# A change to a kernel

A Trainium2 kernel in Tile for eight cores. Each change is traced through the code before it is run; then its result is given, and at the end why.

## The inputs

From the reference program:

~~~python
D_MODEL = 1024
BATCH = 1
SEQ = 1024
DEPTH = 1
HG_HEADS = 4
HG_DK = 128
HG_DV = 128
HG_CHUNK = 64
HG_QK_WIDTH = HG_HEADS * HG_DK
HG_V_WIDTH = HG_HEADS * HG_DV
ATT_Q_HEADS = 8
ATT_KV_HEADS = 2
ATT_GROUP = ATT_Q_HEADS // ATT_KV_HEADS
ATT_HEAD_DIM = 64
ATT_Q_WIDTH = ATT_Q_HEADS * ATT_HEAD_DIM
ATT_KV_WIDTH = ATT_KV_HEADS * ATT_HEAD_DIM
WINDOW = 128
ATT_BLOCK = 128
PROJ_SIZES = (HG_QK_WIDTH, HG_QK_WIDTH, HG_V_WIDTH, HG_V_WIDTH,
              ATT_Q_WIDTH, ATT_KV_WIDTH, ATT_KV_WIDTH, D_MODEL, D_MODEL)
PROJ_WIDTH = sum(PROJ_SIZES)
N_GROUPS = 4
EXPERTS_PER_GROUP = 8
N_EXPERTS = N_GROUPS * EXPERTS_PER_GROUP
TOP_K_IN_GROUP = 2
D_EXPERT = 512
MOE_BLOCK = 256
DN_ALPHA = (2.0 * DEPTH) ** 0.25
DN_BETA = (8.0 * DEPTH) ** -0.25
LN_EPS = 1e-5
RMS_EPS = 1e-6
NEG_INF = -1e30
kernel_name = "hybrid_hgrn2_swa_hiermoe_deepnorm"
_drawn_inputs = setup_float32
def setup_float32(seed: int = 0) -> dict:
    key = jax.random.key(0)
    ks = jax.random.split(key, 20)
    n = jax.random.normal
    f32 = jnp.float32
    L = DEPTH
    return {
        "x": n(ks[0], (BATCH, SEQ, D_MODEL), f32),
        "lb_logits": 0.1 * n(ks[1], (DEPTH + 1, HG_QK_WIDTH), f32),
        "w_in": n(ks[2], (L, D_MODEL, PROJ_WIDTH), f32) * D_MODEL ** -0.5,
        "hg_norm_w": 1.0 + 0.02 * n(ks[3], (L, HG_DV), f32),
        "sinks": 0.5 * n(ks[4], (L, ATT_Q_HEADS), f32),
        "w_branch_a": n(ks[5], (L, HG_V_WIDTH, D_MODEL), f32) * HG_V_WIDTH ** -0.5,
        "w_branch_b": n(ks[6], (L, ATT_Q_WIDTH, D_MODEL), f32) * ATT_Q_WIDTH ** -0.5,
        "w_out": n(ks[7], (L, D_MODEL, D_MODEL), f32) * (D_MODEL ** -0.5 * DN_BETA),
        "ln1_g": 1.0 + 0.02 * n(ks[8], (L, D_MODEL), f32),
        "ln1_b": 0.02 * n(ks[9], (L, D_MODEL), f32),
        "router_group_w": n(ks[10], (L, D_MODEL, N_GROUPS), f32) * D_MODEL ** -0.5,
        "router_group_b": 0.01 * n(ks[11], (L, N_GROUPS), f32),
        "router_expert_w": n(ks[12], (L, D_MODEL, N_EXPERTS), f32) * D_MODEL ** -0.5,
        "router_expert_b": 0.01 * n(ks[13], (L, N_EXPERTS), f32),
        "w_exp_gate": n(ks[14], (L, N_EXPERTS, D_MODEL, D_EXPERT), f32) * D_MODEL ** -0.5,
        "w_exp_up": n(ks[15], (L, N_EXPERTS, D_MODEL, D_EXPERT), f32) * D_MODEL ** -0.5,
        "w_exp_down": n(ks[16], (L, N_EXPERTS, D_EXPERT, D_MODEL), f32) * (D_EXPERT ** -0.5 * DN_BETA),
        "ln2_g": 1.0 + 0.02 * n(ks[17], (L, D_MODEL), f32),
        "ln2_b": 0.02 * n(ks[18], (L, D_MODEL), f32),
    }
def setup_float32(seed=0):
    import zlib
    import numpy as np
    out = dict(_drawn_inputs(seed))
    spreads = {}
    factors = {'lb_logits': 7.395,
     'hg_norm_w': 22.478,
     'sinks': 19.7,
     'router_group_b': 25.445,
     'router_expert_b': 5.706,
     'ln2_g': 8.265,
     'ln2_b': 8.349}
    for name, (base, spread) in spreads.items():
        noise = np.random.default_rng([zlib.crc32(name.encode()), seed]).standard_normal(out[name].shape)
        drawn = base * np.exp(spread * noise) if base else spread * noise
        out[name] = __import__('jax').numpy.asarray(drawn.astype(out[name].dtype))
    for name, factor in factors.items():
        out[name] = (out[name] * factor).astype(out[name].dtype)
    return out
def setup_inputs():
    return {k: jnp.asarray(v).astype(jnp.bfloat16) for k, v in setup_float32(0).items()}
~~~

## The kernel

This version passes the check below. Parts that the changes do not touch are left out, as marked.

~~~python
import ml_dtypes
import numpy as np
import concourse.bass as bass
from concourse import mybir
from concourse.replica_groups import CoreAddress, get_dma_mask_from_physical, logical_to_physical_core_id
ACT = mybir.ActivationFunctionType
ALU = mybir.AluOpType
AX = mybir.AxisListType
BF = mybir.dt.bfloat16
F32 = mybir.dt.float32
I32 = mybir.dt.int32
U32 = mybir.dt.uint32
U16 = mybir.dt.uint16
GROUP = [list(range(8))]
ALPHA = 2.0 ** 0.25
O_HQ, O_HF, O_HI, O_HG, O_AQ, O_AK, O_AV, O_GA = 0, 512, 1024, 1536, 2048, 2560, 2688, 2816
NEG = -1e30
CAP = 128
def input_shard_spec():
    e = ("core_a", "core_b", "hbm")
    return {
        "w_exp_gate": (None, e, None, None),
        "w_exp_up": (None, e, None, None),
        "w_exp_down": (None, e, None, None),
    }
def _constants():
    b16 = ml_dtypes.bfloat16
    t = np.arange(128)
    ident = np.eye(128)
    csuf = (t[:, None] > t[None, :]).astype(np.float64)
    before = (t[:, None] < t[None, :]).astype(np.float64)
    ones = np.ones((128, 128))
    iota = np.broadcast_to(t[None, :] + 1.0, (128, 128))
    small = np.concatenate([ident, csuf, before, ones, ones / 128.0, iota, before + ident], 1)
    msk = np.zeros((8, 128, 128))
    for i in range(7):
        m = 64 >> i
        for a in range(128):
            base = a // (2 * m) * 2 * m
            if a >= base + m:
                msk[i, base : base + m, a] = 1
    msk[7] = ident
    msk = msk.transpose(1, 0, 2).reshape(128, 1024)
    dist = t[:, None] + 128 - np.arange(256)[None, :]
    ok = (dist >= 0) & (dist < 128)
    al = np.zeros((2, 4, 128, 2, 256))
    for f in range(2):
        for h in range(4):
            for j in range(2):
                s = 2.0 ** (-(2 * h + j + 1))
                v = ok if f else ok & (np.arange(256) >= 128)[None, :]
                al[f, h, :, j] = np.where(v, -s * dist, NEG)
    vc = np.zeros((128, 8, 4, 5))
    vc[..., 0] = t[:, None, None]
    vc[..., 1] = 128.0 * np.arange(8)[None, :, None]
    vc[..., 4] = 1.0
    flag = np.zeros((8, 128, 1), np.float32)
    flag[4:] = 1.0
    trash = (1024.0 + t)[:, None].astype(np.float32)
    return dict(
        small=small.astype(b16),
        msk=msk.astype(np.uint16),
        al=al.reshape(8, 128, 512).astype(b16),
        vc=vc.reshape(128, 160).astype(b16),
        flag=flag,
        trash=trash,
    )
def kernel(tc, ins, outs):
    nc = tc.nc
    V, S, P, T, SP = nc.vector, nc.scalar, nc.gpsimd, nc.tensor, nc.sync
    out = outs[0]
    K = {k: nc.inline_tensor(np.ascontiguousarray(v), name="cst_" + k) for k, v in _constants().items()}
# ... lines 73 to 77 left out
    S.preload_act_table_set("natural_log_exp_and_others")
    def rows(ap):
        return ap.rearrange("(k p) f -> p k f", p=128)
    def tt(out, a, b, op, eng=None):
        (eng or V).tensor_tensor(out=out, in0=a, in1=b, op=op)
    def mm(o, l, r, start, stop):
        T.matmul(o, lhsT=l, rhs=r, start=start, stop=stop)
    blk = tc.block(schedule_with_timeline_sim=True)
    with (
        tc.sbuf_pool(name="keep", bufs=1) as kp,
        tc.psum_pool(name="ps", bufs=1) as pp,
        tc.tile_pool(name="dr", bufs=1, space=bass.MemoryType.DRAM) as dp,
    ):
        blk.__enter__()
        def bank(dt=F32, tag="g"):
            return pp.tile([128, 512 if dt == F32 else 1024], dt, name="bank", tag="bank_" + tag, bufs=dict(g=2, h=3, l=2, t=1)[tag])
        small = kp.tile([128, 896], BF, name="small")
        SP.dma_start(out=small[:], in_=K["small"][:])
        ident, csuf, before = small[:, 0:128], small[:, 128:256], small[:, 256:384]
        ones, mean, iota, upto = small[:, 384:512], small[:, 512:640], small[:, 640:768], small[:, 768:896]
        wts = {}
        def expert_tiles(pool, es):
            for e in es:
                t = pool.tile([128, 3, 4096], BF, name=f"we{e}")
                expert_views(e, t, 0, 0)
        def expert_views(e, t, j0, i0):
            for i in range(i0, t.shape[1]):
                a = t[:, i, :].rearrange("p (a b) -> p a b", a=4 if j0 + i == 2 else 8)
                wts[e, j0 + i] = (t, i, a)
        def expert_loads(e, js=(0, 1, 2), after=None):
            for j in js:
                t, i, a = wts[e, j]
                if after is not None:
                    P.tensor_copy(out=t[0:1, i, 0:1], in_=after[0:1, 0:1])
                SP.dma_start(out=a, in_=rows(ins["w_exp_" + ("gate", "up", "down")[j]][0, e]))
        expert_tiles(kp, (0, 1))
        expert_views(2, kp.tile([128, 2, 4096], BF, name="we2"), 0, 0)
        x1d = dp.tile([1024, 1024], BF, name="x1d")
        part = dp.tile([1152, 1024], BF, name="part")
        wr = kp.tile([128, 8, 36], BF, name="wr")
        br = kp.tile([1, 36], BF, name="br")
        vc = kp.tile([128, 8, 4, 5], BF, name="vc")
        trash = kp.tile([128, 1], F32, name="trash")
        x1 = kp.tile([128, 1024], BF, name="x1")
        zero = kp.tile([128, 2, 512], BF, name="zero")
        eps = kp.tile([128, 2], F32, name="eps")
        V.memset(eps[:, 0:1], 1e-6)
        V.memset(eps[:, 1:2], 1e-5)
        lnp = kp.tile([128, 2, 1024], BF, name="lnp")
        lnr = kp.tile([4, 1024], BF, name="lnr")
        V.memset(zero[:], 0.0)
        def warm(rhs, n, w=ident):
            p = bank(F32, "t")
            for i in range(n):
                mm(p[:, 0 : rhs.shape[1]], w, rhs, True, True)
        warm(zero[:, 0, :], 9, zero[:, 1, 0:128])
        def zero_part(a, n, after):
            if after is not None:
                P.tensor_scalar(out=zero[0:1, a % 2, 0:1], in0=after, scalar1=0.0, scalar2=None, op0=ALU.mult)
            SP.dma_start(
                out=part[a * 256 : (a + n) * 256, :].rearrange("(p a) (h f) -> p (a h) f", p=128, h=2),
                in_=zero[:, a % 2 : a % 2 + 1, :].to_broadcast([128, 4 * n, 512]),
            )
        def spread_ln(i0):
            for i in range(2):
                for h in range(2):
                    p = bank(F32, "t")
                    mm(p[:], ident[0:4, i0 + i : i0 + i + 1].to_broadcast([4, 128]), lnr[:, h * 512 : (h + 1) * 512], True, True)
                    S.copy(lnp[:, i, h * 512 : (h + 1) * 512], p[:])
        def split_scaled(src, hi, lo, after=None):
            for h in (slice(0, 512), slice(512, 1024)):
                if after is not None:
                    V.tensor_copy(out=hi[0:1, h.start : h.start + 1], in_=after)
                V.tensor_scalar(out=hi[:, h], in0=src[:, h], scalar1=ALPHA, scalar2=None, op0=ALU.mult)
                V.scalar_tensor_tensor(out=lo[:, h], in0=src[:, h], scalar=ALPHA, in1=hi[:, h], op0=ALU.mult, op1=ALU.subtract)
        def layer_norm(zs, st, g, b, o, pool, nm):
            W = 1024 // len(zs)
            mv = pool.tile([128, 2], F32, name="mv" + nm)
            rs = pool.tile([128, 2], F32, name="rs" + nm)
            u = pool.tile([128, W], F32, name="u" + nm)
            V.bn_aggr(out=mv[:], in_=st[:].rearrange("p a b -> p (a b)"))
            S.activation(out=rs[:, 0:1], in_=mv[:, 1:2], func=ACT.Sqrt, bias=eps[:, 1:2])
            V.scalar_tensor_tensor(out=u[:], in0=zs[0], scalar=mv[:, 0:1], in1=g[:, 0:W], op0=ALU.subtract, op1=ALU.mult)
            V.reciprocal(rs[:, 0:1], rs[:, 0:1])
            V.scalar_tensor_tensor(out=rs[:, 1:2], in0=mv[:, 0:1], scalar=-1.0, in1=rs[:, 0:1], op0=ALU.mult, op1=ALU.mult)
            V.scalar_tensor_tensor(out=o[:, 0:W], in0=u[:], scalar=rs[:, 0:1], in1=b[:, 0:W], op0=ALU.mult, op1=ALU.add)
            for i in range(1, len(zs)):
                h = slice(i * W, (i + 1) * W)
                S.activation(out=o[:, h], in_=zs[i], func=ACT.Identity, scale=rs[:, 0:1], bias=rs[:, 1:2])
                tt(o[:, h], o[:, h], g[:, h], ALU.mult)
                tt(o[:, h], o[:, h], b[:, h], ALU.add)
        late = tc.sbuf_pool(name="late", bufs=1, side="right", reuse_waits="tile")
        with tc.sbuf_pool(name="own", bufs=1) as ow:
            orc = ow.tile([128, 8, 64], BF, name="orc")
            arc = ow.tile([128, 8, 64], BF, name="arc")
            grc = ow.tile([128, 8, 4, 64], BF, name="grc")
            wba = ow.tile([128, 4, 1024], BF, name="wba")
            wbb = ow.tile([128, 4, 1024], BF, name="wbb")
            wo = ow.tile([128, 8, 1024], BF, name="wo")
            xr = ow.tile([128, 1024], BF, name="xr")
            with tc.sbuf_pool(name="mix", bufs=1, side="right") as mx:
                msk = mx.tile([128, 8, 128], U16, name="msk")
                xn = mx.tile([128, 5, 1024], BF, name="xn", tag="xnE")
                wA = mx.tile([128, 8, 320], BF, name="wA", tag="wAg")
                wB = mx.tile([128, 8, 512], BF, name="wB")
                wG = mx.tile([128, 8, 512], BF, name="wG")
                lbt = mx.tile([128, 2, 128], BF, name="lbt")
                alb = mx.tile([128, 2, 512], BF, name="alb")
                flag = mx.tile([128, 1], F32, name="flag")
                snk = mx.tile([128, 2], BF, name="snk")
                nw = mx.tile([128, 1], BF, name="nw")
                def col(o, n):
                    return rows(w_in[:, bass.ds(o, n)])
                SP.dma_start(out=xn[:, 0, :], in_=x[bass.ds(half * 512, 128), :])
# ... lines 192 to 206 left out
                SP.dma_start(out=xn[:, 4, :], in_=x[bass.ds(half * 384, 128), :])
                SP.dma_start(out=alb[:, 0, :], in_=K["al"][bass.ds(pid, 1)].rearrange("a p f -> (a p) f"))
                SP.dma_start(out=alb[:, 1, :], in_=K["al"][bass.ds(head + 4, 1)].rearrange("a p f -> (a p) f"))
                SP.dma_start(out=snk[:], in_=ins["sinks"][0, bass.ds(head * 2, 2)].partition_broadcast(128))
                SP.dma_start(out=flag[:], in_=K["flag"][bass.ds(pid, 1)].rearrange("a p f -> (a p) f"))
                SP.dma_start(out=nw[:], in_=ins["hg_norm_w"][:].rearrange("a p -> p a"), allow_slow_non_contiguous=True)
                SP.dma_start(out=wB[:, :, 128:256], in_=col(O_HG + head * 128, 128))
                SP.dma_start(out=wG[:], in_=col(O_GA + head * 512, 512))
# ... lines 215 to 217 left out
                xT = mx.tile([128, 8, 640], BF, name="xT")
                ef = mx.tile(F4, F32, name="ef", tag="ope", bufs=5)
                def transpose_x(c):
                    tp = bank(BF, "l")
                    for d in range(8):
                        T.transpose(tp[:, d * 128 : (d + 1) * 128], xn[:, c, d * 128 : (d + 1) * 128], ident)
                    o = xT[:, :, c * 128 : (c + 1) * 128]
                    i = tp[:].rearrange("p (a b) -> p a b", a=8)
                    V.tensor_copy(out=o, in_=i)
                pf = bank(F32, "h")
                for c in range(4):
                    transpose_x(c)
                    for d in range(8):
                        mm(pf[:, c * 128 : (c + 1) * 128], xT[:, d, c * 128 : (c + 1) * 128], wA[:, d, 0:128], d == 0, d == 7)
                S.activation(out=ef[:].rearrange("p a b -> p (a b)"), in_=pf[:], func=ACT.Exp, scale=-1.0)
                lb = mx.tile([128, 128], F32, name="lb")
                tt(lb[:], lbt[:, 1, :], lbt[:, 0, :], ALU.subtract)
                V.tensor_scalar(out=lb[:], in0=lb[:], scalar1=40.0, scalar2=None, op0=ALU.min)
                S.activation(out=lb[:], in_=lb[:], func=ACT.Exp)
                S.activation(out=lb[:], in_=lb[:], func=ACT.Ln, bias=1.0)
                S.activation(out=lb[:], in_=lb[:], func=ACT.Exp, scale=-1.0)
                V.tensor_scalar(out=ef[:], in0=ef[:], scalar1=1e18, scalar2=None, op0=ALU.min)
                le = mx.tile(F4, F32, name="le", tag="ope", bufs=5)
                lbb = lb[:].unsqueeze(1).to_broadcast(F4)
                a1 = mx.tile(F4, F32, name="a1", tag="ope", bufs=5)
                a2 = mx.tile(F4, F32, name="a2", tag="ope", bufs=5)
                hi = mx.tile(F4, BF, name="hi")
                lo = mx.tile(F4, BF, name="lo")
                kk = mx.tile(F4, BF, name="kk")
                S.activation(out=a1[:], in_=ef[:], func=ACT.Ln, bias=1.0)
                tt(le[:], ef[:], lbb, ALU.mult)
                S.activation(out=a2[:], in_=le[:], func=ACT.Ln, bias=1.0)
# ... lines 250 to 256 left out
                E = mx.tile([128, 8, 4, 128], BF, name="E", tag="xnE")
                dec = mx.tile([128, 4], F32, name="dec")
# ... lines 259 to 264 left out
                bs = mx.tile([128, 512], F32, name="bs")
                S.copy(bs[:], pd[:])
                S.activation(out=E[:, 7, :, :].rearrange("p c t -> p (c t)"), in_=pd[:], func=ACT.Exp)
                def decays(i):
                    m = 64 >> i
                    D = mx.tile([128, 512], F32, name="D", tag="ope", bufs=5)
                    bv, dv = (ap[:].rearrange("p (b w m) -> p b w m", w=2, m=m) for ap in (bs, D))
                    ref = bv[:, :, 0, m - 1 : m].to_broadcast([128, 256 // m, m])
                    tt(dv[:, :, 0, :], ref, bv[:, :, 0, :], ALU.subtract, P)
                    tt(dv[:, :, 1, :], bv[:, :, 1, :], ref, ALU.subtract)
                    S.activation(out=E[:, i, :, :].rearrange("p c t -> p (c t)"), in_=D[:], func=ACT.Exp)
                def proj(o, tag="g"):
                    p = bank(F32, tag)
                    for d in range(8):
                        mm(p[:], o[:, d, :], xT[:, d, 0:512], d == 0, d == 7)
                    return p
                def sigmoid(p, o=None):
                    e = mx.tile([128, 512], F32, name="sge", tag="ope", bufs=5)
                    S.activation(out=e[:], in_=p[:], func=ACT.Exp, scale=-1.0)
                    V.tensor_scalar(out=e[:], in0=e[:], scalar1=1e18, scalar2=None, op0=ALU.min)
                    S.activation(out=e[:], in_=e[:], func=ACT.Ln, bias=1.0)
                    S.activation(out=e[:] if o is None else o, in_=e[:] if o is None else e[:].rearrange("p (a b) -> p a b", a=8), func=ACT.Exp, scale=-1.0)
                    return e
                pq = proj(wB[:, :, 0:128])
                eq = sigmoid(pq)
                qs = mx.tile([128, 512], BF, name="qs")
                tt(qs[:], pq[:], eq[:], ALU.mult)
                vt = mx.tile([128, 4, 192], BF, name="vt")
# ... lines 293 to 300 left out
                ks = mx.tile(F4, BF, name="ks")
# ... lines 302 to 306 left out
                st = mx.tile(F4, F32, name="stt")
                fin = mx.tile([128, 128], BF, name="fin")
# ... lines 309 to 318 left out
                frc = mx.tile([128, 8, 128], BF, name="frc")
                with tc.collective(replica_groups=GROUP, shared_outs=[frc[:]], sems=1) as cc:
# ... lines 321 to 335 left out
                    expert_loads(0, (0,), after=fin[:])
                    cc.wait_inc(rv, n, acquire=[frc[:]])
                for i in (4, 5, 6, 0, 1, 2, 3):
                    decays(i)
# ... lines 340 to 342 left out
                kT = mx.tile([128, 512], BF, name="kTh")
                V.tensor_copy(out=kT[:], in_=pk[:, 0:512])
                sT = mx.tile(F4, BF, name="sT")
# ... lines 346 to 349 left out
                for i in (4, 5, 6, 0, 1, 2, 3):
                    m = 64 >> i
                    Z = mx.tile([128, 512], BF, name="Z", tag="Z", bufs=3)
                    def halves(ap, j):
                        return ap.rearrange("p (b w m) -> p b w m", w=2, m=m)[:, :, j, :]
                    Ei = E[:, i, :, :].rearrange("p c t -> p (c t)")
# ... lines 356 to 367 left out
                qB = mx.tile([128, 512], BF, name="qB")
                tt(qB[:], qs[:], E[:, 7, :, :].rearrange("p c t -> p (c t)"), ALU.mult)
                with tc.collective(replica_groups=GROUP, shared_outs=[orc[:], arc[:], grc[:]], sems=3) as cc:
                    incs = {}
                    def flat(t):
                        return t[:].rearrange("p r c t -> p r (c t)") if len(t.shape) == 4 else t[:]
                    def send(i, dst, src):
                        incs[i] = cc.remote_dma_broadcast_einops(
                            flat(dst), flat(src), remote_sem=cc.sems[i], rearrange="R p S f -> S p R f"
                        )
                    pg = proj(wB[:, :, 128:256])
                    eg = sigmoid(pg)
                    nwf = mx.tile([128, 1], F32, name="nwf")
                    V.tensor_copy(out=nwf[:], in_=nw[:])
                    gw_ = mx.tile([128, 512], BF, name="gw_")
                    V.scalar_tensor_tensor(out=gw_[:], in0=pg[:], scalar=nwf[:], in1=eg[:], op0=ALU.mult, op1=ALU.mult)
                    sin = mx.tile([128, 128], F32, name="sin")
# ... lines 385 to 392 left out
                    sb = mx.tile(F4, BF, name="sb")
# ... lines 394 to 405 left out
                    sq = mx.tile([128, 512], BF, name="sq")
# ... lines 407 to 409 left out
                    hsd = mx.tile([128, 8, 64], BF, name="hsd")
                    ot = mx.tile([128, 512], BF, name="ot")
                    tt(ot[:], po[:], gw_[:], ALU.mult)
                    rst = mx.tile([128, 512], F32, name="rst", tag="ope", bufs=5)
# ... lines 414 to 420 left out
                    zero_part(1, 1, hsd[0:1, 0, 0:1])
                    cc.wait_inc(cc.sems[0], incs[0], acquire=[orc[:]])
                    kTa = mx.tile([128, 640], BF, name="kTa")
                    qT = mx.tile([128, 2, 512], BF, name="qT")
# ... lines 425 to 436 left out
                    vh = mx.tile([128, 64], BF, name="vh")
# ... lines 438 to 441 left out
                    snf = mx.tile([128, 2], F32, name="snf")
# ... lines 443 to 446 left out
                    for u in range(2):
                        for j in range(2):
# ... lines 449 to 454 left out
                            sm = mx.tile([128, 4, 2], F32, name="sm", tag="sm", bufs=4)
# ... lines 456 to 459 left out
                            pr = mx.tile(A2, BF, name="pr", tag="pr", bufs=4)
# ... lines 461 to 470 left out
                    gsd = mx.tile([128, 8, 4, 64], BF, name="gsd", tag="wAg")
                    asd = mx.tile([128, 8, 64], BF, name="asd")
                    def gate(ct):
                        p = proj(wG[:, :, ct * 128 : (ct + 1) * 128], "gghh"[ct])
                        e = mx.tile([128, 512], F32, name="sge", tag="ope", bufs=5)
                        S.activation(out=e[:], in_=p[:], func=ACT.Tanh, scale=0.5)
                        V.tensor_scalar(
                            out=gsd[:, :, ct, :], in0=e[:].rearrange("p (a b) -> p a b", a=8), scalar1=0.5, scalar2=0.5, op0=ALU.mult, op1=ALU.add
                        )
                    def values(u):
                        pv = bank(F32, "l")
                        for j in range(2):
                            r = slice(j * 64, j * 64 + 64)
                            pr = prs[u, j]
                            tpp = bank(BF, "t" if j else "h")
                            for q in range(4):
                                T.transpose(tpp[:, q * 128 : (q + 1) * 128], pr[:, q // 2, (q % 2) * 128 : (q % 2) * 128 + 128], ident)
                            pT = mx.tile([128, 4, 128], BF, name="pT", tag="pT", bufs=2)
                            V.tensor_copy(out=pT[:].rearrange("p a b -> p (a b)"), in_=tpp[:, 0:512])
                            for w in range(2):
                                for b in range(2):
                                    i = 2 * u + w + b
                                    vk = vh[:] if i == 0 else vt[:, i - 1, 128:192]
                                    mm(pv[r, w * 128 : (w + 1) * 128], vk, pT[:, w * 2 + b, :], b == 0, b == 1)
                        S.copy(asd[:, 4 * u : 4 * u + 4, :], pv[:, 0:256].rearrange("p (a b) -> p a b", a=4))
                    gate(0)
                    gate(1)
# ... lines 498 to 507 left out
                    ps = {}
                    def branch(br_, w, o):
                        ov = o[:].rearrange("p (f h) t -> p h f t", f=2)
                        for b in range(2):
                            p = bank(F32, "h" if br_ == 0 else "l")
                            for c in range(4):
                                j = b * 4 + c
                                for k in range(4):
                                    mm(p[:, c * 128 : (c + 1) * 128], w[:, k, j * 128 : (j + 1) * 128], ov[:, k], k == 0, k == 3)
                            ps[br_, b] = p[:].rearrange("p (c f t) -> p c f t", c=4, f=2)
                    branch(0, wba, orc)
                    for i, t in ((2, grc), (1, arc)):
                        cc.wait_inc(cc.sems[i], incs[i], acquire=[t[:]])
            lt = late.__enter__()
            expert_tiles(lt, (3,))
            expert_views(2, lt.tile([128, 1, 4096], BF, name="wd2"), 2, 0)
            lw = lt
            mT = lw.tile([128, 8, 128], BF, name="mT")
            tmp = lw.tile([128, 2, 4, 128], BF, name="tmp")
            tm2 = lw.tile([128, 2, 4, 128], BF, name="tm2")
            gv = grc[:].rearrange("p (f h) c t -> p h c f t", f=2)
            def v4(ap):
                return ap.rearrange("p c (f t) -> p c f t", f=2)
            zp = [bank() for i in range(2)]
            for i in range(2):
                mm(zp[i][:], ident, x1[:, i * 512 : (i + 1) * 512], True, False)
                mm(zp[i][:], ident, xr[:, i * 512 : (i + 1) * 512], False, False)
            branch(1, wbb, arc)
            for b in range(2):
# ... lines 537 to 540 left out
            for b in range(2):
                for i in range(2):
                    for j in range(4 * b, 4 * b + 4):
                        mm(zp[i][:], mT[:, j, :], wo[:, j, i * 512 : (i + 1) * 512], False, j == 7)
            warm(mT[:, 0:4, :].rearrange("p a b -> p (a b)"), 12)
            st = lw.tile([128, 2, 6], F32, name="st")
            for i in range(2):
                V.bn_stats(out=st[:, i, :], in_=zp[i][:])
            layer_norm([p[:] for p in zp], st, lnp[:, 0, :], lnp[:, 1, :], x1, lw, "1")
        with tc.sbuf_pool(name="moe", bufs=1) as mo:
            wrc = mo.tile([128, 8, 4], F32, name="wrc")
            with tc.collective(replica_groups=GROUP, shared_outs=[x1d[:], wrc[:]], sems=3) as cc:
                cut = (0, 512, 1024)
                def gather_x1(i):
                    c = slice(cut[i], cut[i + 1])
                    return cc.remote_dma_broadcast_einops(
                        x1d[:, c].rearrange("(r p) f -> p r f", r=8), x1[:, c], remote_sem=cc.sems[i], repeat="R p f -> S p R f"
                    )
                ns = [gather_x1(0)]
                tc.keep_in_program_order(S.preload_act_table_set("exp_and_others"))
                x1T = mo.tile([128, 8, 128], BF, name="x1T")
                for b in range(2):
                    tp = bank(BF, "h")
                    for d in range(4):
                        T.transpose(tp[:, d * 128 : (d + 1) * 128], x1[:, (4 * b + d) * 128 : (4 * b + d + 1) * 128], ident)
                    V.tensor_copy(out=x1T[:, 4 * b : 4 * b + 4, :].rearrange("p a b -> p (a b)"), in_=tp[:, 0:512])
                p = bank()
                for d in range(8):
                    mm(p[:, 0:36], x1T[:, d, :], wr[:, d, :], d == 0, False)
                mm(p[:, 0:36], ones[0:1, :], br[0:1, :], False, True)
                lg = p
                r1 = mo.tile([128, 8], F32, name="r1")
                eg4 = mo.tile([128, 4], F32, name="eg4")
                pen = mo.tile([128, 4], F32, name="pen")
                el = mo.tile([128, 4, 8], F32, name="el")
                t8 = mo.tile([128, 8], F32, name="t8")
# ... lines 577 to 580 left out
                V.tensor_scalar(out=r1[:, 1:2], in0=r1[:, 0:1], scalar1=-1.0, scalar2=None, op0=ALU.mult)
                S.activation(out=eg4[:], in_=lg[:, 0:4], func=ACT.Exp, bias=r1[:, 1:2], accum_out=r1[:, 2:3])
                V.max(out=t8[:], in_=elf)
                tt(r1[:, 3:4], t8[:, 1:2], t8[:, 0:1], ALU.subtract)
                S.activation(out=r1[:, 3:4], in_=r1[:, 3:4], func=ACT.Exp)
                ww = mo.tile([128, 32], F32, name="ww")
                w2 = mo.tile([128, 32], F32, name="w2")
# ... lines 588 to 592 left out
                V.tensor_scalar(out=ww[:], in0=ww[:], scalar1=r1[:, 4:5], scalar2=None, op0=ALU.mult)
                n1 = cc.remote_dma_broadcast_einops(
                    wrc[:], ww[:].rearrange("p (a b) -> p a b", a=8), remote_sem=cc.sems[2], rearrange="R p S f -> S p R f"
                )
                ns.append(gather_x1(1))
                zero_part(2, 1, ww[0:1, 0:1])
                cc.wait_inc(cc.sems[2], n1, acquire=[wrc[:]])
                for i in range(2):
                    cc.wait_inc(cc.sems[i], ns[i], acquire=[x1d[:, cut[i] : cut[i + 1]]])
            R4 = [128, 8, 4]
            M = mo.tile(R4, BF, name="M")
# ... lines 604 to 607 left out
            pp_ = bank()
            mm(pp_[:, 0:32], upto, Mf, True, False)
            for d in range(1, 8):
                mm(pp_[:, d * 4 : 32], ones, Mf[:, 0 : 32 - d * 4], False, d == 7)
            pos = mo.tile(R4, F32, name="pos")
            posf = pos[:].rearrange("p a b -> p (a b)")
            tt(posf, pp_[:, 0:32], Mf, ALU.mult)
            ah = mo.tile([128, 1024], BF, name="ah")
            al = mo.tile([128, 1024], BF, name="al")
            def moe_pass(first):
                sl = mo.tile([128, 4, 5], F32, name="sl", tag="sl")
                gi = mo.tile([128, 4], I32, name="gi", tag="gi")
                sw = mo.tile([128, 4], F32, name="sw", tag="sw")
                inv = mo.tile([128, 4], F32, name="inv", tag="inv")
                si = mo.tile([128, 4], I32, name="si", tag="si")
                xgs = []
                for e in range(4):
                    OH = mo.tile([128, 8, 128], BF, name="OH", tag="OH", bufs=2)
                    for r in range(8):
                        (P if r > 5 and e == 0 else V).tensor_scalar(out=OH[:, r, :], in0=iota, scalar1=pos[:, r, e : e + 1], scalar2=None, op0=ALU.is_equal)
                    pi = bank(F32, "h")
                    for r in range(8):
                        mm(pi[:, 0:5], OH[:, r, :], vc[:, r, e, :], r == 0, False)
                        mm(pi[:, 0:1], OH[:, r, :], vc[:, r, e, 1:2], False, r == 7)
                    V.tensor_copy(out=gi[:, e : e + 1], in_=pi[:, 0:1])
                    V.tensor_copy(out=sl[:, e, :], in_=pi[:, 0:5])
                    xg = mo.tile([128, 1024], BF, name="xg", tag="xg", bufs=4)
# ... lines 635 to 651 left out
                for e in range(4):
                    xg = xgs[e]
                    tp = bank(BF, "l")
                    for d in range(8):
                        T.transpose(tp[:, d * 128 : (d + 1) * 128], xg[:, d * 128 : (d + 1) * 128], ident)
                    xgT = mo.tile([128, 8, 128], BF, name="xgT", tag="xgT", bufs=2)
                    V.tensor_copy(out=xgT[:].rearrange("p a b -> p (a b)"), in_=tp[:])
                    ph = []
                    for w in (wts[e, 0][2], wts[e, 1][2]):
# ... lines 661 to 665 left out
                    sg = mo.tile([128, 512], F32, name="sg", tag="sg", bufs=2)
                    S.activation(out=sg[:], in_=ph[0][:], func=ACT.Silu)
                    h = mo.tile([128, 4, 128], BF, name="h", tag="h", bufs=2)
                    hv = h[:].rearrange("p a b -> p (a b)")
                    for q in range(2 if e == 3 else 1):
                        b = slice(q * 256, q * 256 + 256) if e == 3 else slice(0, 512)
                        tt(hv[:, b], ph[1][:, b], sg[:, b], ALU.mult)
                    if first and e < 2:
                        expert_loads(3, ((0,), (1, 2))[e], after=h[:, 0, :])
                    y = mo.tile([128, 1024], BF, name="y", tag="y", bufs=4)
                    for i in range(2):
# ... lines 677 to 680 left out
                        if i:
                            S.activation(out=o, in_=p[:], func=ACT.Copy, scale=sw[:, e : e + 1])
                        else:
                            V.tensor_scalar(out=o, in0=p[:], scalar1=sw[:, e : e + 1], scalar2=None, op0=ALU.mult)
                    P.indirect_dma_start(
                        out=part[:],
                        out_offset=bass.IndirectOffsetOnAxis(ap=si[:, e : e + 1].bitcast(U32), axis=0),
                        in_=y[:],
# ... lines 689 to 691 left out
                    if first and e == 1:
                        split_scaled(x1, ah, al, y[0:1, 0:1])
                return y
            y_last = moe_pass(True)
            pc = bank(F32, "h")
            for d in range(8):
                mm(pc[:, 0:4], ones, M[:, d, :], d == 0, d == 7)
            more = mo.tile([1, 16], F32, name="more")
            nmore = mo.tile([1, 1], I32, name="nmore")
            V.reduce_max(out=more[:, 8:9], in_=pc[0:1, 0:4], axis=AX.X)
            V.tensor_scalar(out=more[:, 0:7], in0=iota[0:1, 0:7], scalar1=float(CAP), scalar2=more[:, 8:9], op0=ALU.mult, op1=ALU.is_lt)
            V.reduce_sum(out=more[:, 9:10], in_=more[:, 0:7], axis=AX.X)
            V.tensor_copy(out=nmore[:], in_=more[:, 9:10])
            n_more = nc.values_load(nmore[:], min_val=0, max_val=7)
            with tc.If(n_more > 0):
                with tc.For_i(0, n_more):
                    V.tensor_scalar(out=posf, in0=posf, scalar1=float(-CAP), scalar2=None, op0=ALU.add)
                    moe_pass(False)
            NP = 4
            W = 1024 // NP
            st = mo.tile([128, NP, 6], F32, name="st2")
            prc = [mo.tile([128, 8, W], BF, name=f"prc{i}") for i in range(NP)]
            fin = [mo.tile([128, 8, W], BF, name=f"fin{i}") for i in range(NP)]
            pv_ = part[0:1024, :].rearrange("(r p) f -> p r f", r=8)
            with tc.collective(replica_groups=GROUP, shared_outs=[p[:] for p in prc], sems=NP) as cc:
                ns = [
                    cc.remote_dma_broadcast_einops(
                        prc[i][:], pv_[:, :, i * W : (i + 1) * W], remote_sem=cc.sems[i], rearrange="R p S f -> S p R f"
                    )
                    for i in range(NP)
                ]
                for i in range(NP):
                    cc.wait_inc(cc.sems[i], ns[i], acquire=[prc[i][:]])
            spread_ln(2)
            zs = [bank(F32, "hhhl"[i])[:, 0:W] for i in range(NP)]
            warm(y_last[:, 512:1024], 20)
            for i in range(NP):
                s = slice(i * W, (i + 1) * W)
                mm(zs[i], ident, ah[:, s], True, False)
                mm(zs[i], ident, al[:, s], False, False)
                for r in range(8):
                    mm(zs[i], ident, prc[i][:, r, :], False, r == 7)
                V.bn_stats(out=st[:, i, :], in_=zs[i])
            x2 = mo.tile([128, 1024], BF, name="x2")
            layer_norm(zs, st, lnp[:, 0, :], lnp[:, 1, :], x2, mo, "2")
            blk.__exit__(None, None, None)
            with tc.collective(replica_groups=GROUP, shared_outs=[p[:] for p in fin], sems=NP) as cc:
                for arm in tc.SwitchCoreId([mybir.EngineType.Pool, mybir.EngineType.SP], n=128):
                    rank, node = arm.logical % 8, arm.node_id_4
                    phys = [logical_to_physical_core_id(arm.logical - rank + r, node) for r in range(8)]
                    mask = [get_dma_mask_from_physical(phys[r], phys[0]) for r in range(8)]
                    if rank == 0:
                        cc.wait_entry_barrier(synchronizes=[p[:] for p in fin])
                        for f in range(2):
                            SP.dma_start(out=out[0][f * 512 : f * 512 + 64, :], in_=x2[f * 64 : (f + 1) * 64, :])
                        for i in range(NP):
                            cc.wait_inc(cc.sems[i], sum(m.bit_count() for m in mask[1:]), acquire=[fin[i][:]])
                            for f in range(2):
                                o = out[0][f * 512 + 64 : (f + 1) * 512, i * W : (i + 1) * W]
                                SP.dma_start(
                                    out=o.rearrange("(r t) f -> t r f", r=7), in_=fin[i][f * 64 : (f + 1) * 64, 1:8, :]
                                )
                    else:
                        to = CoreAddress.from_physical(phys[0])
                        for i in range(NP):
                            cc.remote_dma(
                                fin[i][:, rank, :],
                                x2[:, i * W : (i + 1) * W],
                                remote_sem=cc.sems[i],
                                pid=to.pnc,
                                routing_id=to.rid,
                                dma_engine_mask=mask[rank],
                            )
        late.__exit__(None, None, None)
~~~

## The check

Each version is built for the chip and then run in the instruction-level simulator with its race detector on. The run must end, and the outputs must be finite and agree with the reference within bounds. A version can fail by a data race, a semaphore race, a deadlock, NaN or inf, wrong values, a read of memory that it has not written, or a refusal by the build. The simulator fills memory that was never written with NaN and refuses most reads of bytes that still belong to an earlier tile. Tile gives a tile its slot at its first write; tiles of one tag take their slots in the order in which the code first writes them, while other ready work may be reordered; a deadlock over slots is found when the kernel is built. The race detector takes semaphore waits and drains, with what follows from them, as order. Queue order serves between TensorE's matmuls and transposes, except in the row-tile case below; on another engine it does not order a compute instruction's write after an earlier compute instruction's read, whatever the distance. It also counts as data races, when nothing orders them, two engines on one PSUM bank and 32-partition quadrant, reads included; two matmuls from different row tiles of one tiling mode into one bank and quadrant; and two Pool instructions in which different Q7 cores both read or both write the same 16 partitions, the cores being counted from each operand's start partition. A wait on an engine's compute instruction covers its earlier compute instructions. Most reads of SBUF or PSUM bytes last written under another tensor's name are refused, padding included.

## Change 1, to the kernel above

~~~diff
--- before.py
+++ after.py
@@ -31,7 +31,8 @@
     before = (t[:, None] < t[None, :]).astype(np.float64)
     ones = np.ones((128, 128))
     iota = np.broadcast_to(t[None, :] + 1.0, (128, 128))
-    small = np.concatenate([ident, csuf, before, ones, ones / 128.0, iota, before + ident], 1)
+    spread = (np.arange(112)[None, :] == 48 + t[:, None] % 16).astype(np.float64)
+    small = np.concatenate([ident, csuf, ones, ones / 128.0, iota, before + ident, spread], 1)
     msk = np.zeros((8, 128, 128))
     for i in range(7):
         m = 64 >> i
@@ -91,10 +92,10 @@
         blk.__enter__()
         def bank(dt=F32, tag="g"):
             return pp.tile([128, 512 if dt == F32 else 1024], dt, name="bank", tag="bank_" + tag, bufs=dict(g=2, h=3, l=2, t=1)[tag])
-        small = kp.tile([128, 896], BF, name="small")
+        small = kp.tile([128, 880], BF, name="small")
         SP.dma_start(out=small[:], in_=K["small"][:])
-        ident, csuf, before = small[:, 0:128], small[:, 128:256], small[:, 256:384]
-        ones, mean, iota, upto = small[:, 384:512], small[:, 512:640], small[:, 640:768], small[:, 768:896]
+        ident, csuf, ones, mean, iota, upto = (small[:, i * 128 : i * 128 + 128] for i in range(6))
+        spread = small[:, 768:880]
         wts = {}
         def expert_tiles(pool, es):
             for e in es:
@@ -150,13 +151,13 @@
                     V.tensor_copy(out=hi[0:1, h.start : h.start + 1], in_=after)
                 V.tensor_scalar(out=hi[:, h], in0=src[:, h], scalar1=ALPHA, scalar2=None, op0=ALU.mult)
                 V.scalar_tensor_tensor(out=lo[:, h], in0=src[:, h], scalar=ALPHA, in1=hi[:, h], op0=ALU.mult, op1=ALU.subtract)
-        def layer_norm(zs, st, g, b, o, pool, nm):
+        def layer_norm(zs, st, g, b, o, pool, nm, n=128):
             W = 1024 // len(zs)
-            mv = pool.tile([128, 2], F32, name="mv" + nm)
-            rs = pool.tile([128, 2], F32, name="rs" + nm)
-            u = pool.tile([128, W], F32, name="u" + nm)
+            mv = pool.tile([n, 2], F32, name="mv" + nm)
+            rs = pool.tile([n, 2], F32, name="rs" + nm)
+            u = pool.tile([n, W], F32, name="u" + nm)
             V.bn_aggr(out=mv[:], in_=st[:].rearrange("p a b -> p (a b)"))
-            S.activation(out=rs[:, 0:1], in_=mv[:, 1:2], func=ACT.Sqrt, bias=eps[:, 1:2])
+            S.activation(out=rs[:, 0:1], in_=mv[:, 1:2], func=ACT.Sqrt, bias=eps[0:n, 1:2])
             V.scalar_tensor_tensor(out=u[:], in0=zs[0], scalar=mv[:, 0:1], in1=g[:, 0:W], op0=ALU.subtract, op1=ALU.mult)
             V.reciprocal(rs[:, 0:1], rs[:, 0:1])
             V.scalar_tensor_tensor(out=rs[:, 1:2], in0=mv[:, 0:1], scalar=-1.0, in1=rs[:, 0:1], op0=ALU.mult, op1=ALU.mult)
@@ -563,7 +564,7 @@
                     tp = bank(BF, "h")
                     for d in range(4):
                         T.transpose(tp[:, d * 128 : (d + 1) * 128], x1[:, (4 * b + d) * 128 : (4 * b + d + 1) * 128], ident)
-                    V.tensor_copy(out=x1T[:, 4 * b : 4 * b + 4, :].rearrange("p a b -> p (a b)"), in_=tp[:, 0:512])
+                    (V.tensor_copy if b else S.copy)(x1T[:, 4 * b : 4 * b + 4, :].rearrange("p a b -> p (a b)"), tp[:, 0:512])
                 p = bank()
                 for d in range(8):
                     mm(p[:, 0:36], x1T[:, d, :], wr[:, d, :], d == 0, False)
@@ -707,56 +708,58 @@
                 with tc.For_i(0, n_more):
                     V.tensor_scalar(out=posf, in0=posf, scalar1=float(-CAP), scalar2=None, op0=ALU.add)
                     moe_pass(False)
-            NP = 4
-            W = 1024 // NP
-            st = mo.tile([128, NP, 6], F32, name="st2")
-            prc = [mo.tile([128, 8, W], BF, name=f"prc{i}") for i in range(NP)]
-            fin = [mo.tile([128, 8, W], BF, name=f"fin{i}") for i in range(NP)]
-            pv_ = part[0:1024, :].rearrange("(r p) f -> p r f", r=8)
-            with tc.collective(replica_groups=GROUP, shared_outs=[p[:] for p in prc], sems=NP) as cc:
+            W = 512
+            pieces = [(h, slice(i * W, (i + 1) * W)) for h in range(2) for i in range(2)]
+            prc = [mo.tile([128, 4, W], BF, name=f"prc{i}") for i in range(4)]
+            fin = [mo.tile([64, 8, 1024], BF, name=f"fin{h}") for h in range(2)]
+            x2 = [mo.tile([64, 1024], BF, name=f"x2{h}") for h in range(2)]
+            pv_ = part[0:1024, :].rearrange("(r h g t) f -> h t r g f", r=8, h=2, g=4)
+            with tc.collective(replica_groups=GROUP, shared_outs=[p[:] for p in prc], sems=4) as cc:
                 ns = [
                     cc.remote_dma_broadcast_einops(
-                        prc[i][:], pv_[:, :, i * W : (i + 1) * W], remote_sem=cc.sems[i], rearrange="R p S f -> S p R f"
+                        prc[i][:].rearrange_multi_partition("(r t) g f -> r t g f", r=8),
+                        pv_[h][:, :, :, s],
+                        remote_sem=cc.sems[i],
+                        rearrange="R t S g f -> S R t g f",
                     )
-                    for i in range(NP)
+                    for i, (h, s) in enumerate(pieces)
                 ]
-                for i in range(NP):
+                for i in range(4):
                     cc.wait_inc(cc.sems[i], ns[i], acquire=[prc[i][:]])
             spread_ln(2)
-            zs = [bank(F32, "hhhl"[i])[:, 0:W] for i in range(NP)]
+            zs = [bank(F32, "hhhl"[i])[0:64, :] for i in range(4)]
             warm(y_last[:, 512:1024], 20)
-            for i in range(NP):
-                s = slice(i * W, (i + 1) * W)
-                mm(zs[i], ident, ah[:, s], True, False)
-                mm(zs[i], ident, al[:, s], False, False)
-                for r in range(8):
-                    mm(zs[i], ident, prc[i][:, r, :], False, r == 7)
-                V.bn_stats(out=st[:, i, :], in_=zs[i])
-            x2 = mo.tile([128, 1024], BF, name="x2")
-            layer_norm(zs, st, lnp[:, 0, :], lnp[:, 1, :], x2, mo, "2")
+            for h in range(2):
+                st = mo.tile([64, 2, 6], F32, name=f"st{h}")
+                for i in range(2 * h, 2 * h + 2):
+                    s = pieces[i][1]
+                    rw = slice(h * 64, (h + 1) * 64)
+                    mm(zs[i], ident[:, rw], ah[:, s], True, False)
+                    mm(zs[i], ident[:, rw], al[:, s], False, False)
+                    for g in range(4):
+                        mm(zs[i], spread[:, 48 - 16 * g : 112 - 16 * g], prc[i][:, g, :], False, g == 3)
+                    V.bn_stats(out=st[:, i % 2, :], in_=zs[i])
+                layer_norm(zs[2 * h : 2 * h + 2], st, lnp[0:64, 0, :], lnp[0:64, 1, :], x2[h], mo, f"2{h}", 64)
             blk.__exit__(None, None, None)
-            with tc.collective(replica_groups=GROUP, shared_outs=[p[:] for p in fin], sems=NP) as cc:
+            with tc.collective(replica_groups=GROUP, shared_outs=[p[:] for p in fin], sems=4) as cc:
                 for arm in tc.SwitchCoreId([mybir.EngineType.Pool, mybir.EngineType.SP], n=128):
                     rank, node = arm.logical % 8, arm.node_id_4
                     phys = [logical_to_physical_core_id(arm.logical - rank + r, node) for r in range(8)]
                     mask = [get_dma_mask_from_physical(phys[r], phys[0]) for r in range(8)]
                     if rank == 0:
                         cc.wait_entry_barrier(synchronizes=[p[:] for p in fin])
-                        for f in range(2):
-                            SP.dma_start(out=out[0][f * 512 : f * 512 + 64, :], in_=x2[f * 64 : (f + 1) * 64, :])
-                        for i in range(NP):
-                            cc.wait_inc(cc.sems[i], sum(m.bit_count() for m in mask[1:]), acquire=[fin[i][:]])
-                            for f in range(2):
-                                o = out[0][f * 512 + 64 : (f + 1) * 512, i * W : (i + 1) * W]
-                                SP.dma_start(
-                                    out=o.rearrange("(r t) f -> t r f", r=7), in_=fin[i][f * 64 : (f + 1) * 64, 1:8, :]
-                                )
+                        for i, (h, s) in enumerate(pieces):
+                            cc.wait_inc(cc.sems[i], sum(m.bit_count() for m in mask[1:]), acquire=[fin[h][:, :, s]])
+                            o = out[0][h * 512 + 64 : (h + 1) * 512, s]
+                            SP.dma_start(out=o.rearrange("(r t) f -> t r f", r=7), in_=fin[h][:, 1:8, s])
+                            if i % 2:
+                                SP.dma_start(out=out[0][h * 512 : h * 512 + 64, :], in_=x2[h][:])
                     else:
                         to = CoreAddress.from_physical(phys[0])
-                        for i in range(NP):
+                        for i, (h, s) in enumerate(pieces):
                             cc.remote_dma(
-                                fin[i][:, rank, :],
-                                x2[:, i * W : (i + 1) * W],
+                                fin[h][:, rank, s],
+                                x2[h][:, s],
                                 remote_sem=cc.sems[i],
                                 pid=to.pnc,
                                 routing_id=to.rid,
~~~

### Trace

1. Hunks in order.
 - `_constants`: `before` leaves `small` as a block, and a 112-column `spread` joins it. The tile `small` goes from 896 to 880 columns and its views are re-cut.
 - `layer_norm`: a row count `n` sizes `mv`, `rs`, `u` and the `eps` slice.
 - Router: the b = 0 copy into `x1T` moves to `S.copy`.
 - Final part: `prc` becomes four [128, 4, 512] tiles, `fin` two [64, 8, 1024], `x2` two [64, 1024]. The combine goes by half h and column piece, `zs` banks use partitions 0-63, and the last gather follows the same pieces on four semaphores.

2. Constant layout. The concatenation is 6 × 128 + 112 = 880, equal to the tile. The generator gives ident 0, csuf 128, ones 256, mean 384, iota 512, upto 640, in the order of the concatenation. `spread = small[:, 768:880]` is the remaining 112. `before + ident` still uses the numpy `before`. The kernel-side name `before` is gone. No printed line uses it; the left-out lines cannot be inspected for it.

3. Does `spread` select the right row? Entry (t, c) is 1 at c = 48 + t%16. The slice for g begins at 48 - 16g, so output column m = 16g + t%16.
 - g = 0: slice 48:112, m = 0..15.
 - g = 1: slice 32:96, m = 16..31.
 - g = 3: slice 0:64, m = 48..63.
 All slices are 64 wide and inside 112. Each matmul sums the eight partitions with equal t%16, which is the sum over r if the partitions are (r t) with 16 tokens.

4. Is `prc` laid out so? `pv_` splits 1024 rows as (r h g t), with t = 1024/(8·2·4) = 16. The row is 128r + 64h + 16g + t, and `pv_[h]` has axes t, r, g, f. The einops left side `"R t S g f"` prefixes the sender R to the source axes t, S, g, f = 16, 8, 4, 512. The right side `"S R t g f"` leaves R, t, g, f = 8, 16, 4, 512, the shape of the `prc` view `"(r t) g f -> r t g f"`. The old pair, `"R p S f -> S p R f"`, reads in the same way. Sender R therefore fills partitions 16R..16R+15 with all four g; R = 0 fills 0-15, R = 3 fills 48-63, R = 7 fills 112-127. Every byte is written, the core's own included if the broadcast reaches itself, as the old r = 0..7 sum already required.

5. Does a later axis step partitions in that transfer? The Trainium skill (DMA page) warns that the partition comes from dim 0 only and later steps stay in the row. Once R is fixed, dim 0 is t, over 16 partitions, while g and f are steps within 4096 bytes. The view with R and t both over partitions is only what the collective helper cuts; its lowering is not printed.

6. Combine by hand. h = 0, i = 0: `ident[:, 0:64]` copies ah rows 0-63 to output rows 0-63, adds al, then g adds row 16g + t of the half. h = 1, i = 3: `ident[:, 64:128]` maps row 64 + m to m, and `pv_[1]` supplies rows 64 + 16g + t. The two agree. Column pieces are s = 0:512 for i = 0, 2 and 512:1024 for i = 1, 3, matching ah, al and `prc`.

7. PSUM. `"hhhl"[i]` takes three h banks and one l bank, within bufs 3 and 2. Each output is 512 fp32, exactly one bank. `start=True` occurs once per bank, so no group clears another's bits; M = 64 covers two full quadrants. The moving operand is 512 columns. Could the ScalarE read of `zs[1]` meet VectorE on that bank? `bn_stats` on `zs[1]` precedes `bn_aggr`, then Sqrt, reciprocal and `rs`, on which the Identity activation depends. VectorE's `scalar_tensor_tensor` reads `zs[0]`, another bank. Half 1 uses separate banks while half 0 is normalized. Closed.

8. `layer_norm` at n = 64: `mv`, `rs`, `u` and `st` are 64 rows, `lnp[0:64, …]` and `eps[0:64, 1:2]` start at partition 0, and `x2[h]` and `zs` start at 0. All VectorE inputs start in one quadrant. W = 512, so the loop at i = 1 writes `o[:, 512:1024]` and the first part writes 0:512; all of `x2[h]` is written. The first call keeps n = 128.

9. `S.copy(x1T…, tp[:, 0:512])` reads bf16 PSUM and writes bf16 SBUF, both legal on ScalarE, with positional order as in `S.copy(bs[:], pd[:])`. b = 0 and b = 1 use separate h tiles and disjoint `x1T` ranges. The router matmuls read both after Tile's dependencies.

10. Final gather. A sender writes `fin[h][:, rank, s]` from `x2[h][:, s]`, both [64, 512]. Piece i uses semaphore i, and rank 0 waits on the sum of mask bits for ranks 1..7 before reading `fin[h][:, 1:8, s]`. Column 0 of `fin` is never read. Is it safe that `fin[0]` serves two semaphores? Pieces 0 and 1 have disjoint columns, and each read names only its acquired columns. Output row h·512 + 64 + 64(r-1) + t matches slot r, partition t. `x2[h]` goes to h·512..h·512+63. All 1024 rows and both column halves are covered. The 64-partition dim still divides by every power of two up to 16.

11. Space. Narrow tiles reserve full columns. `fin` grows by 16384, `x2` by 2048, `u` from 1024 to 4096; the total must be formed.
 - keep: 1760 + 65536 + 576 + 72 + 320 + 4 + 2048 + 2048 + 8 + 4096 + 2048 = 78516.
 - late: 32768 + 6144 + 48 + 16 + 2048 = 41024.
 - moe: tiles through `nmore` 37876, then prc 16384, fin 32768, x2 4096, statistics 128, u 4096, giving 95348.
 Total 214888, against the skill's (SBUF page) approximate 208 KiB, 212992. That is 1896 over.

12. Does that total refuse the build? The same sum for the passing mixer phase: keep 78548 (old `small`), own 40960, and the printed mix tiles. The mix tiles come to about 93968: msk, xn, wA, wB, wG, lbt and alb 36352; xT and the ope slots 20480; the rest about 37100, taking F4 as [128, 4, 128] and A2 as [128, 2, 256]. The sum is about 213476, itself above 212992, before any tile on left-out lines. So 212992 cannot be the builder's bound here, and the true bound is at least 213476 plus hidden tiles. The new peak exceeds the printed part by about 1.4 KB. The step leaves a real but undecided refusal risk.

13. Waits and left-out lines. `moe_pass` is partly left out and untouched. `part` is read by the broadcast through the same tensor, so Tile still orders the scatter writes first. The removed per-piece waits are replaced by four waits with matching `ns[i]`.

14. Weighing. Indices, banks, semaphores and shapes agree. The riskiest access is the broadcast into 16-partition slices of `prc`, closed by `rearrange="R t S g f -> S R t g f"` against the (r t) view and the `spread` slice. The remaining danger is SBUF space, which would be met first, at the build, but step 12 shows the approximate bound does not bind. Forecast: the version is expected to pass.

Verdict before the run: it passes the check (chance of passing: 72 in 100).

### Result

The version was refused by the build.

~~~text
ValueError: Not enough space for pool "moe" with 93.375 kb per partition, max_allocated=0 in MemoryType.SB. There was 90.96875 kb per partition left
Pool allocated at kernel.py:631
~~~

## Trying a fix

The message gives two sizes: pool "moe" wants 93.375 kb, 95616 bytes per partition, and 90.96875 kb, 93152 bytes, was left. The excess is 2464 bytes. A tile of 64 rows reserves its columns on all partitions, so `fin`, changed from four [128, 8, 256] tiles to two [64, 8, 1024] tiles, goes from 16384 to 32768 bytes. That line is the largest growth; `x2` adds 2048 and the two `u` tiles 3072. A repair has to free 2464 bytes. Sharing the `u` slot frees only 2048. Slot 0 of `fin` is never written or read: senders have rank 1 to 7 and core 0 reads `1:8`. Dropping it from both tiles frees 2 × 2048 = 4096 bytes and leaves the split by halves intact.

~~~diff
--- before.py
+++ after.py
@@ -712,5 +712,5 @@
             pieces = [(h, slice(i * W, (i + 1) * W)) for h in range(2) for i in range(2)]
             prc = [mo.tile([128, 4, W], BF, name=f"prc{i}") for i in range(4)]
-            fin = [mo.tile([64, 8, 1024], BF, name=f"fin{h}") for h in range(2)]
+            fin = [mo.tile([64, 7, 1024], BF, name=f"fin{h}") for h in range(2)]
             x2 = [mo.tile([64, 1024], BF, name=f"x2{h}") for h in range(2)]
             pv_ = part[0:1024, :].rearrange("(r h g t) f -> h t r g f", r=8, h=2, g=4)
@@ -752,5 +752,5 @@
                             cc.wait_inc(cc.sems[i], sum(m.bit_count() for m in mask[1:]), acquire=[fin[h][:, :, s]])
                             o = out[0][h * 512 + 64 : (h + 1) * 512, s]
-                            SP.dma_start(out=o.rearrange("(r t) f -> t r f", r=7), in_=fin[h][:, 1:8, s])
+                            SP.dma_start(out=o.rearrange("(r t) f -> t r f", r=7), in_=fin[h][:, :, s])
                             if i % 2:
                                 SP.dma_start(out=out[0][h * 512 : h * 512 + 64, :], in_=x2[h][:])
@@ -759,5 +759,5 @@
                         for i, (h, s) in enumerate(pieces):
                             cc.remote_dma(
-                                fin[h][:, rank, s],
+                                fin[h][:, rank - 1, s],
                                 x2[h][:, s],
                                 remote_sem=cc.sems[i],
~~~

The pool falls to 95616 - 4096 = 91520 bytes, 1632 below the 93152 that were left. Rank r now writes slot r - 1, and the store reads slots 0 to 6 in the same row order, so the output mapping is unchanged and rank 0 never forms the index. The message may have hidden a later fault: the five-axis broadcast into 16-partition slices is new, and left-out lines could still name `before`. Those weigh less than the closed space total. Chance of passing: 85 in 100.

The patched version passed the check.

The pass confirms that 4096 bytes freed from `fin` are enough and that the five-axis broadcast holds; the patched version was not run on a chip. The patch cures the fault, adds no order and keeps the split by halves. Its forecast only guessed that left-out lines might name `before`; the pass bears no such fault out. It gives up only the unused slot 0. One 128-row `fin` for both halves, [128, 8, 1024], would free 16384 bytes.

## Why change 1 failed

The deciding rule is that SBUF is reserved by row bytes on all partitions, whatever the row count. Before the change, the printed moe tiles came to 73828 bytes before padding, so the pool had about 19 KB to spare. The four 128-row `fin` tiles and the one `x2` used every partition that they reserved.

On a chip. The build refuses this version, so no program exists and nothing reaches a chip.

The trace in hindsight. Step 11 reached the cause: "Total 214888, against the skill's (SBUF page) approximate 208 KiB, 212992. That is 1896 over." Step 12 then discarded it with "So 212992 cannot be the builder's bound here".

That rested on mixer tiles "the rest about 37100", which were never itemised. Added up with F4 as [128, 4, 128] and A2 as [128, 2, 256], as step 12 took them, the rest is 36134. The mix tiles are then 92966, not 93968, and the mixer phase 212474, which is 518 under 212992. Padding and tiles on left-out lines are not included. The printed lines therefore gave no counterexample to the bound.

Step 11 also added no padding. Rounding each tile's row up to 32 bytes gives the 268 bytes by which the pool exceeds its figure. The room left is 300 bytes less than 212992 minus its keep and late sums. The same rounding of the printed keep and late tiles gives 140 of these; the printed lines do not account for the other 160. Step 14 repeated step 12's error in "the approximate bound does not bind". The layout of steps 3 and 4, the banks of step 7 and the semaphores of step 10 hold, and the patched version keeps them.

To carry over. Count the row bytes of every SBUF slot (`bufs` per tag, sized to the tag's largest tile) in full, however few rows its tiles have, so that a 128-row tile split into two 64-row tiles of the same row length, each with its own tag, counts twice. Round each row up to 32 bytes and compare the pool's sum with what the open pools leave of about 208 KiB. Discard that bound only when an itemised count of a version that builds exceeds it.
